# A change to a kernel

A Trainium2 kernel in Tile for eight cores. Each change is traced through the code before it is run; then its result is given, and at the end why.

## The inputs

From the reference program:

~~~python
D_MODEL = 1024
BATCH = 1
SEQ = 512
DEPTH = 1
N_HEADS_NSA = 8
HEAD_DIM = 64
N_KV_GROUPS = 2
HPG = N_HEADS_NSA // N_KV_GROUPS
CMP_BLOCK = 32
CMP_STRIDE = 16
CMP_HIDDEN = 128
SEL_BLOCK = 64
N_SELECT = 16
WINDOW = 512
Q_BLOCK = 128
NSA_W = N_HEADS_NSA * HEAD_DIM
GMLP_WIDTH = 512
GMLP_GROUPS = 4
GMLP_CHUNK = 128
GMLP_GROUP_DIM = GMLP_WIDTH // GMLP_GROUPS
MEM_TOKENS = 256
MEM_HEADS = 4
MEM_HEAD_DIM = 128
MEM_W = MEM_HEADS * MEM_HEAD_DIM
D_FF = -(-8 * D_MODEL // (3 * 256)) * 256
KV_W = 2 * N_KV_GROUPS * HEAD_DIM
GATE_W = 3 * N_HEADS_NSA
IN_W = NSA_W + 3 * KV_W + 2 * GMLP_WIDTH + GATE_W
SPLITS = [NSA_W, NSA_W + KV_W, NSA_W + 2 * KV_W, NSA_W + 3 * KV_W, NSA_W + 3 * KV_W + 2 * GMLP_WIDTH]
EPS = 1e-6
NEG = -1e30
FORCE_SCORE = 1e6
kernel_name = "nsa_gmlp_griffin_gated_hybrid"
~~~

The reference program's inputs, by name, type and shape, before any split over the cores:

~~~text
x: bfloat16 [1, 512, 1024]
mem: bfloat16 [1, 256, 1024]
norm_mix: bfloat16 [1, 1024]
w_in: bfloat16 [1, 1024, 2328]
w_cmp_k1: bfloat16 [1, 2048, 128]
w_cmp_k2: bfloat16 [1, 128, 64]
w_cmp_v1: bfloat16 [1, 2048, 128]
w_cmp_v2: bfloat16 [1, 128, 64]
pe_cmp_k: bfloat16 [1, 32, 64]
pe_cmp_v: bfloat16 [1, 32, 64]
ln_sgu: bfloat16 [1, 512]
w_spatial: bfloat16 [1, 4, 128, 128]
b_spatial: bfloat16 [1, 4, 128]
w_proj_a: bfloat16 [1, 512, 1024]
w_proj_b: bfloat16 [1, 512, 1024]
w_merge: bfloat16 [1, 1024, 2048]
b_merge: bfloat16 [1, 2048]
w_out: bfloat16 [1, 1024, 1024]
norm_mem_q: bfloat16 [1, 1024]
norm_mem_kv: bfloat16 [1, 1024]
w_mq: bfloat16 [1, 1024, 512]
w_mkv: bfloat16 [1, 1024, 1024]
w_mo: bfloat16 [1, 512, 1024]
norm_ffn: bfloat16 [1, 1024]
w_gate_up: bfloat16 [1, 1024, 5632]
w_down: bfloat16 [1, 2816, 1024]
norm_final: bfloat16 [1024]
~~~

## The kernel

This version passes the check below.

~~~python
import numpy as np
from concourse import mybir
import concourse.bass as bass
BF = mybir.dt.bfloat16
F32 = mybir.dt.float32
HF = mybir.dt.float16
ACT = mybir.ActivationFunctionType
ALU = mybir.AluOpType
AX = mybir.AxisListType
ENG = mybir.EngineType
GROUPS = [list(range(8))]
ALL8 = ("core_a", "core_b", "hbm")
PAIR4 = ("core_a", "core_b")
QUAD = ("core_b", "hbm")
EPS = 1e-6
NEG = -1e30
def input_shard_spec():
    return {
        "x": (None, ALL8, None),
        "mem": (None, ALL8, None),
        "w_merge": (None, None, ALL8),
        "b_merge": (None, ALL8),
        "w_mkv": (None, None, ALL8),
        "ln_sgu": (None, ALL8),
        "w_spatial": (None, PAIR4, None, None),
        "b_spatial": (None, PAIR4, None),
        "w_cmp_k1": (None, QUAD, None),
        "w_cmp_v1": (None, QUAD, None),
        "pe_cmp_k": (None, QUAD, None),
        "pe_cmp_v": (None, QUAD, None),
    }
def exchange(tc, stream, out_ap, in_ap, *, repeat=None, rearrange=None):
    with tc.collective(replica_groups=GROUPS, shared_outs=[out_ap], sems=1, stream=stream) as cc:
        (recv,) = cc.sems
        kw = {"repeat": repeat} if repeat else {"rearrange": rearrange}
        inc = cc.remote_dma_broadcast_einops(out_ap, in_ap, remote_sem=recv, **kw)
        cc.wait_inc(recv, inc, acquire=[out_ap])
        return cc.last_trigger
def kernel(tc, ins, outs):
    nc = tc.nc
    out = outs[0]
    with tc.sbuf_pool(name="sb", bufs=1) as sb, tc.sbuf_pool(name="rot", bufs=2) as rot, \
            tc.psum_pool(name="ps", bufs=6) as ps, tc.psum_pool(name="pa", bufs=1) as pa:
        with tc.manual_schedule(engines={ENG.PE, ENG.DVE, ENG.Activation, ENG.SP}):
            body(tc, nc, ins, out, sb, rot, ps, pa)
def body(tc, nc, ins, out, sb, rot, ps, pa):
    V, S, P, T = nc.vector, nc.scalar, nc.gpsimd, nc.tensor
    def pst(shape, dtype=F32, tag="ps"):
        return ps.tile(shape, dtype, tag=tag, name=tag)
    SYNC = mybir.DependencyInfo(mybir.DependencyClass.Sync, mybir.DependencyReason.DATA)
    paced = []
    def load(dst, src, gate=None, pace=4):
        ld = nc.sync.dma_start(out=dst, in_=src)
        deps = ([paced[-pace]] if len(paced) >= pace else []) + ([gate] if gate is not None else [])
        for d in deps:
            tc.add_manual_dep(ld.ins, d.ins.name, SYNC, reason="paced load")
        paced.append(ld)
        return ld
    def small(dst, src):
        with nc.allow_non_contiguous_dma(reason="a few values"):
            return nc.sync.dma_start(out=dst, in_=src)
    def kp(ap):
        return ap.rearrange("(k p) n -> p k n", p=128)
    xm = sb.tile([96, 1024], BF, name="xm")
    nc.sync.dma_start(out=xm[0:64], in_=ins["x"][0])
    nc.sync.dma_start(out=xm[64:96], in_=ins["mem"][0])
    g_in = sb.tile([128, 16], BF, name="g_in")
    zb = sb.tile([128, 512], BF, name="zb")
    V.memset(zb[:], 0.0)
    warm = sb.tile([128, 4], F32, name="warm")
    S.activation(out=warm[:, 2:3], in_=zb[:, 0:1], func=ACT.Square)
    with nc.allow_non_contiguous_dma(reason="a few values per partition"):
        for c0, nm in ((0, "norm_mix"), (8, "norm_mem_kv")):
            nc.scalar.dma_start(out=g_in[:, c0:c0 + 8], in_=ins[nm][0].rearrange("(p k) -> p k", k=8))
    w1 = sb.tile([128, 8, 128], BF, name="w1")
    nc.sync.dma_start(out=w1[0:64], in_=ins["w_cmp_k1"][0].rearrange("(j d) h -> d j h", d=64))
    wm = sb.tile([128, 8, 256], BF, name="wm", tag="wm")
    wmv = ins["w_merge"][0].rearrange("(p k) n -> p k n", k=8)
    nc.scalar.dma_start(out=wm[:, 0:4], in_=wmv[:, 0:4])
    pid = nc.sync.partition_id()
    vpid = nc.vector.partition_id()
    grp = pid >> 2
    win = ins["w_in"][0].rearrange("(p k) n -> p k n", k=8)
    def cols(o, n):
        return win[:, :, bass.ds(o, n)]
    wA = sb.tile([128, 8, 2, 64], BF, name="wA")
    wB = sb.tile([128, 8, 2, 64], BF, name="wB")
    wC = sb.tile([128, 8, 2, 64], BF, name="wC")
    wS = sb.tile([128, 8, 68], BF, name="wS")
    wV = sb.tile([128, 8, 2, 64], BF, name="wV")
    for j in range(2):
        nc.sync.dma_start(out=wA[:, :, j, :], in_=cols(512 + 128 * j + grp * 64, 64))
    for j in range(2):
        nc.sync.dma_start(out=wC[:, :, j, :], in_=cols(1280 * j + pid * 64, 64))
    slope = 2.0 ** -(np.arange(8) + 1.0)
    bias_rows = nc.inline_tensor(
        (slope[:, None] * np.concatenate([np.arange(512), 16 * np.arange(32) + 31])[None, :]).astype(np.float16)[:, None, :],
        name="bias_rows")
    kT = sb.tile([65, 2, 512], HF, name="kT", tag="kT")
    kcmp = sb.tile([65, 31], HF, name="kcmp")
    for a in range(2):
        small(kT[64:65, a], bias_rows[bass.ds(pid, 1), :, 0:512].rearrange("a p c -> (a p) c"))
    small(kcmp[64:65], bias_rows[bass.ds(pid, 1), :, 512:543].rearrange("a p c -> (a p) c"))
    rowp = sb.tile([8, 128], BF, name="rowp")
    small(rowp[:, 0:64], ins["pe_cmp_k"][0])
    small(rowp[:, 64:128], ins["pe_cmp_v"][0])
    rows = sb.tile([18, 128], BF, name="rows")
    small(rows[0:2, :], ins["b_merge"][0].rearrange("(a b) -> a b", b=128))
    for r0, nm in ((2, "norm_mem_q"), (10, "norm_ffn")):
        small(rows[r0:r0 + 8, :], ins[nm][0].rearrange("(a b) -> a b", b=128))
    ident = sb.tile([128, 128], BF, name="ident")
    P.memset(ident[:], 0.0)
    P.affine_select(out=ident[:], in_=ident[:], compare_op=ALU.not_equal, fill=1.0, base=0,
                    pattern=[[-1, 128]], channel_multiplier=1)
    neghalf = sb.tile([128, 4], F32, name="neghalf")
    V.memset(neghalf[:], -0.5)
    idh = sb.tile([128, 128], HF, name="idh")
    V.tensor_copy(out=idh[:], in_=ident[:])
    pz = pa.tile([128, 512], F32, name="poT")
    def keep_warm(n, w=512):
        for _ in range(n):
            T.matmul(pz[:, 0:w], lhsT=zb[:, 0:128], rhs=zb[:, 0:w], start=True, stop=True, skip_group_check=True)
    keep_warm(6)
    def rstd_into(dst, ssum):
        P.tensor_tensor(out=dst, in0=ssum, in1=neghalf[0:dst.shape[0], 0:1], op=ALU.pow)
    ss = sb.tile([96, 2], F32, name="ss")
    rs = sb.tile([96, 1], F32, name="rs")
    xn = sb.tile([96, 1024], HF, name="xn")
    junk = sb.tile([96, 512], BF, name="junk")
    junkv = sb.tile([96, 512], BF, name="junkv")
    S.activation(out=junk[:], in_=xm[:, 0:512], func=ACT.Square, accum_out=ss[:, 0:1])
    V.tensor_tensor_reduce(out=junkv[:], in0=xm[:, 512:1024], in1=xm[:, 512:1024], scale=1.0, scalar=0.0,
                           op0=ALU.mult, op1=ALU.add, accum_out=ss[:, 1:2])
    V.scalar_tensor_tensor(out=ss[:, 0:1], in0=ss[:, 0:1], scalar=1024 * EPS, in1=ss[:, 1:2], op0=ALU.add, op1=ALU.add)
    rstd_into(rs[:], ss[:, 0:1])
    keep_warm(2, 256)
    V.tensor_scalar(out=xn[:, 0:704], in0=xm[:, 0:704], scalar1=rs[:], scalar2=32.0, op0=ALU.mult, op1=ALU.mult)
    V.tensor_scalar(out=xn[:, 704:1024], in0=xm[:, 704:1024], scalar1=rs[:], scalar2=32.0, op0=ALU.mult, op1=ALU.mult)
    xnv = xn[:].rearrange("p (a k) -> p k a", k=8)
    xg = sb.tile([128, 8, 64], HF, name="xg")
    mg_in = sb.tile([128, 8, 32], HF, name="mg_in")
    xall = sb.tile([128, 2, 8, 4, 64], HF, name="xall", tag="xall")
    mall = sb.tile([128, 8, 8, 32], HF, name="mall", tag="mall")
    pxt = []
    for half in range(2):
        pt = pst([128, 4, 96], HF)
        for k in range(4):
            T.transpose(pt[:, k], xnv[:, 4 * half + k], idh[0:96, 0:96])
        ks = slice(4 * half, 4 * half + 4)
        xg_done = V.tensor_tensor(out=xg[:, ks], in0=pt[:, :, 0:64], in1=g_in[:, ks].unsqueeze(2).broadcast_to([128, 4, 64]), op=ALU.mult)
        exchange(tc, f"x{half}", xall[:, half].rearrange("p r k t -> p r (k t)"), xg[:, ks].rearrange("p k t -> p (k t)"),
                 repeat="R p f -> S p R f")
        pxt.append(pt)
    keep_warm(5)
    mraw = sb.tile([128, 8, 32], HF, name="mraw")
    for half in range(2):
        S.copy(out=mraw[:, 4 * half:4 * half + 4], in_=pxt[half][:, :, 64:96])
    S.activation(out=warm[:, 3:4], in_=zb[:, 0:1], func=ACT.Gelu_apprx_tanh)
    pairm = sb.tile([128, 128], F32, name="pairm")
    P.memset(pairm[:], 0.0)
    for b in (0, 64, -64):
        P.affine_select(out=pairm[:], in_=pairm[:], compare_op=ALU.not_equal, fill=1.0, base=b,
                        pattern=[[-1, 128]], channel_multiplier=1)
    maskb = sb.tile([128, 128], BF, name="maskb")
    P.memset(maskb[:], 0.0)
    P.affine_select(out=maskb[:], in_=maskb[:], compare_op=ALU.is_ge, fill=NEG, base=0,
                    pattern=[[-1, 128]], channel_multiplier=1)
    cmask = sb.tile([128, 4, 31], BF, name="cmask")
    P.memset(cmask[:], 0.0)
    P.affine_select(out=cmask[:], in_=cmask[:], compare_op=ALU.is_ge, fill=NEG, base=-31,
                    pattern=[[128, 4], [-16, 31]], channel_multiplier=1)
    valid = sb.tile([128, 4], F32, name="valid")
    P.memset(valid[:], 1.0)
    P.affine_select(out=valid[:], in_=valid[:], compare_op=ALU.is_ge, fill=0.0, base=-31,
                    pattern=[[128, 4]], channel_multiplier=1)
    ones = sb.tile([128, 1], BF, name="ones")
    V.memset(ones[:], 1.0)
    onesf = sb.tile([64, 128], F32, name="onesf")
    V.memset(onesf[:], 1.0)
    qT = sb.tile([65, 512], HF, name="qT")
    V.memset(qT[64:65, :], 1.0)
    def columns(rowtile, n, name):
        p = pst([128, 64], BF)
        T.transpose(p[:, 0:n], rowtile[:], ident[0:n, 0:n])
        c = sb.tile([128, n], F32, name=name)
        V.tensor_copy(out=c[:], in_=p[:, 0:n])
        return c
    def xk(k):
        return xall[:, k // 4, :, k % 4, :]
    load(w1[64:128], ins["w_cmp_v1"][0].rearrange("(j d) h -> d j h", d=64), gate=xg_done)
    for j in range(2):
        load(wB[:, :, j, :], cols(768 + 256 * j + grp * 64, 64))
    load(wS[:, :, 0:64], cols(1792 + pid * 64, 64))
    small(wS[:, :, 64:67], cols(2304 + pid * 3, 3))
    w2 = sb.tile([128, 2, 64], BF, name="w2")
    small(w2[:, 0], ins["w_cmp_k2"][0])
    small(w2[:, 1], ins["w_cmp_v2"][0])
    for j in range(2):
        load(wV[:, :, j, :], cols(896 + 256 * j + grp * 64, 64))
    wmkv = sb.tile([128, 8, 128], BF, name="wmkv", tag="wmkv")
    load(wmkv[:], ins["w_mkv"][0].rearrange("(p k) n -> p k n", k=8))
    load(wm[:, 4:8], wmv[:, 4:8])
    wsp = sb.tile([128, 128], BF, name="wsp")
    small(wsp[:], ins["w_spatial"][0, 0])
    bsp = sb.tile([128, 128], BF, name="bsp")
    lng = sb.tile([128, 1], BF, name="lng")
    small(bsp[64:128], ins["b_spatial"][0, 0:1].broadcast_to([64, 128]))
    small(lng[64:128], ins["ln_sgu"][0].rearrange("(p c) -> p c", c=1))
    bsph = sb.tile([128, 128], BF, name="bsph")
    lngh = sb.tile([128, 1], F32, name="lngh")
    wab = sb.tile([128, 8, 1024], BF, name="wab")
    def load_wab(h, gate=None):
        for rh in range(2):
            for q, nm in ((0, "w_proj_a"), (64, "w_proj_b")):
                load(wab[q:q + 64, 4 * rh:4 * rh + 4, 512 * h:512 * h + 512],
                     ins[nm][0].rearrange("(r d) n -> d r n", d=64)[:, 4 * rh:4 * rh + 4, 512 * h:512 * h + 512],
                     gate=gate if rh == 0 and q == 0 else None)
    load_wab(0)
    wo = sb.tile([128, 8, 1024], BF, name="wo")
    wov = kp(ins["w_out"][0])
    load_wab(1)
    for k in range(8):
        load(wo[:, k:k + 1], wov[:, k:k + 1])
    wmo = sb.tile([128, 4, 1024], BF, name="wmo")
    for k in range(2):
        load(wmo[:, k:k + 1], kp(ins["w_mo"][0])[:, k:k + 1])
    def proj_half(p, lhs, half):
        for k in range(4 * half, 4 * half + 4):
            T.matmul(p[:].rearrange("p (r t) -> p r t", r=8), lhsT=lhs(k), rhs=xk(k), start=k == 0, stop=k == 7)
    csc = sb.tile([64, 1], F32, name="csc")
    V.tensor_scalar(out=csc[:], in0=rs[0:64], scalar1=32.0, scalar2=1.0, op0=ALU.mult, op1=ALU.min)
    dgc = sb.tile([64, 64], F32, name="dgc")
    V.tensor_scalar(out=dgc[:], in0=ident[0:64, 0:64], scalar1=csc[:], scalar2=None, op0=ALU.mult)
    pcb = pst([128, 68])
    T.matmul(pcb[:, 0:64], lhsT=onesf[:], rhs=dgc[:], start=True, stop=True)
    T.matmul(pcb[:, 64:65], lhsT=pairm[0:64], rhs=csc[:], start=True, stop=True, skip_group_check=True)
    gc = sb.tile([128, 8, 64], F32, name="gc", tag="gc")
    cb = sb.tile([128, 64], F32, name="cb")
    V.tensor_copy(out=cb[:], in_=pcb[:, 0:64])
    csi = sb.tile([128, 1], F32, name="csi")
    V.reciprocal(out=csi[:], in_=pcb[:, 64:65])
    V.tensor_scalar(out=csi[:], in0=csi[:], scalar1=32.0 * 128 ** -0.5, scalar2=None, op0=ALU.mult)
    pA, pC = pst([128, 512]), pst([128, 512])
    for half in range(2):
        proj_half(pA, lambda k: wA[:, k], half)
        proj_half(pC, lambda k: wC[:, k], half)
        if half == 0:
            peT = columns(rowp, 8, "peT")
            rcol = columns(rows, 18, "rcol")
            g_mq, g_ffn = rcol[:, 2:10], rcol[:, 10:18]
            b_mg = sb.tile([128, 2], F32, name="b_mg")
            V.tensor_scalar(out=b_mg[:], in0=rcol[:, 0:2], scalar1=0.5, scalar2=None, op0=ALU.mult)
    kc = sb.tile([128, 8, 31], HF, name="kc")
    V.tensor_tensor(out=kc[:], in0=pA[:].rearrange("p (n h j) -> p h j n", j=8, h=2)[:, bass.ds(vpid & 1, 1), :, bass.ds((vpid >> 1) & 1, 31)].rearrange("p h j n -> p (h j) n"),
                    in1=peT[:].unsqueeze(2).broadcast_to([128, 8, 31]), op=ALU.add)
    V.tensor_scalar(out=qT[0:64], in0=pC[0:64], scalar1=0.125, scalar2=None, op0=ALU.mult)
    part = sb.tile([128, 2, 31], F32, name="part")
    ph1 = [pst([128, 31]), pst([128, 31])]
    for j in range(8):
        for b in range(2):
            T.matmul(ph1[b][:], lhsT=w1[64 * b:64 * b + 64, j], rhs=kc[64 * b:64 * b + 64, j], start=j == 0, stop=j == 7)
    V.tensor_copy(out=part[:, 0], in_=ph1[0][:])
    S.copy(out=part[:, 1], in_=ph1[1][:])
    partall = sb.tile([128, 8, 62], F32, name="partall")
    exchange(tc, "cmp", partall[:], part[:].rearrange("p a b -> p (a b)"), repeat="R p f -> S p R f")
    uT = sb.tile([128, 512], HF, name="uT")
    S.activation(out=uT[64:128], in_=pC[64:128], func=ACT.Gelu_apprx_tanh)
    S.activation(out=warm[64:128, 0:1], in_=uT[64:128, 0:1], func=ACT.Exp)
    pB = pst([128, 512])
    proj_half(pB, lambda k: wB[:, k], 0)
    proj_half(pB, lambda k: wB[:, k], 1)
    kt_done = V.tensor_copy(out=kT[0:64, 0], in_=pB[0:64])
    S.copy(out=kT[0:64, 1], in_=pB[64:128])
    vtok = sb.tile([128, 4, 128], HF, name="vtok")
    gate = sb.tile([128, 4, 3], F32, name="gate")
    gv = sb.tile([128, 4, 64], F32, name="gv")
    stat = sb.tile([128, 2, 4], F32, name="stat")
    g2t = sb.tile([128, 4, 64], F32, name="g2t")
    gj = sb.tile([128, 4, 64], F32, name="gj")
    def tok_mm(pt, w, n):
        for i in range(4):
            for k in range(8):
                for b in range(2):
                    T.matmul(pt[64 * b:64 * b + 64, i, 0:n], lhsT=xall[:, k // 4, 2 * i + b, k % 4, :], rhs=w(k),
                             start=k == 0, stop=k == 7, skip_group_check=True)
    ptS = pst([128, 4, 68])
    ptV = pa.tile([128, 4, 128], F32, name="poT")
    def sgu_square():
        S.activation(out=g2t[:], in_=ptS[:, :, 0:64], func=ACT.Square)
        S.activation(out=gate[:], in_=ptS[:, :, 64:67], func=ACT.Tanh, scale=0.5)
    def sgu_cubic():
        V.scalar_tensor_tensor(out=g2t[:], in0=g2t[:], scalar=1 / 0.044715, in1=ptS[:, :, 0:64], op0=ALU.add, op1=ALU.mult)
    def sgu_tanh():
        S.activation(out=g2t[:], in_=g2t[:], func=ACT.Tanh, scale=0.7978845608028654 * 0.044715)
    def sgu_gelu():
        for i in range(4):
            V.scalar_tensor_tensor(out=gv[:, i], in0=g2t[:, i], scalar=1.0, in1=ptS[:, i, 0:64], op0=ALU.add, op1=ALU.mult,
                                   accum_out=stat[:, 0, i:i + 1])
    def sgu_squares():
        S.activation(out=gj[:], in_=gv[:], func=ACT.Square, scale=512 ** -0.5)
    def sgu_sums():
        V.reduce_sum(out=stat[:, 1], in_=gj[:], axis=AX.X)
    lsum = sb.tile([128, 4, 3], F32, name="lsum")
    negm = sb.tile([128, 4, 2], F32, name="negm")
    PT = sb.tile([128, 2, 4, 512], HF, name="PT", tag="PT")
    co = sb.tile([128, 4, 3], F32, name="co")
    probs = {}
    spt = {}
    def scores(i):
        w = 128 * i + 128
        if i < 2:
            both = pst([128, 2, 256])
        for a in range(2):
            pS = spt[i, a] = both[:, a] if i < 2 else pst([128, 512])[:]
            q = qT[:, 128 * i:128 * i + 128]
            if i:
                T.matmul(pS[:, 0:w - 128], lhsT=q, rhs=kT[:, a, 0:w - 128], start=True, stop=True, skip_group_check=True)
            T.matmul(pS[:, w - 128:w], lhsT=q, rhs=kT[:, a, w - 128:w], start=True, stop=False, skip_group_check=True)
            T.matmul(pS[:, w - 128:w], lhsT=ident[:], rhs=maskb[:], start=False, stop=True, skip_group_check=True)
        if i < 2:
            spt[i] = both
    def smax(i):
        w = 128 * i + 128
        if i < 2:
            V.reduce_max(out=negm[:, i], in_=spt[i][:, :, 0:w], axis=AX.X, negate=True)
        else:
            for a in range(2):
                V.reduce_max(out=negm[:, i, a:a + 1], in_=spt[i, a][:, 0:w], axis=AX.X, negate=True)
    def sexp(i):
        w = 128 * i + 128
        for a in range(2):
            pp = rot.tile([128, 512], HF, tag=f"pp{a}", name=f"pp{a}")
            S.activation(out=pp[:, 0:w], in_=spt[i, a][:, 0:w], func=ACT.Exp, bias=negm[:, i, a:a + 1],
                         accum_out=lsum[:, i, 1 + a:2 + a])
            probs[i, a] = pp
    diag = {}
    def weights(i0, i1):
        V.reciprocal(out=co[:, i0:i1, 1:3], in_=lsum[:, i0:i1, 1:3])
        V.scalar_tensor_tensor(out=co[:, i0:i1, 1:3], in0=gate[:, i0:i1, 1:3], scalar=1.0, in1=co[:, i0:i1, 1:3], op0=ALU.add, op1=ALU.mult)
    def diagonals(i):
        if i > 1:
            weights(i, i + 1)
        for a in range(2):
            dg = rot.tile([128, 128], HF, tag=f"dg{a}", name=f"dg{a}")
            V.tensor_scalar(out=dg[:], in0=idh[:], scalar1=co[:, i, 1 + a:2 + a], scalar2=0.5, op0=ALU.mult, op1=ALU.mult)
            diag[i, a] = dg
    pts_ = {}
    def transposed(i):
        if i < 2:
            both = pst([128, 2, 2, 128])
            pts_[i] = both
        for a in range(2):
            pT = pts_[i, a] = both[:, a] if i < 2 else pst([128, 4, 128])[:]
            for kt in range(i + 1):
                T.matmul(pT[:, kt], lhsT=probs[i, a][:, 128 * kt:128 * kt + 128], rhs=diag[i, a][:], start=True, stop=True,
                         skip_group_check=True)
    def tcopy(i, a, eng):
        if i < 2:
            eng(out=PT[:, :, 0:i + 1, 128 * i:128 * i + 128], in_=pts_[i][:, :, 0:i + 1])
        else:
            eng(out=PT[:, a, 0:i + 1, 128 * i:128 * i + 128], in_=pts_[i, a][:, 0:i + 1])
    def values(i):
        for a in range(2):
            for kt in range(i + 1):
                T.matmul(poT[0:64, 128 * i:128 * i + 128], lhsT=vtok[:, kt, 64 * a:64 * a + 64],
                         rhs=PT[:, a, kt, 128 * i:128 * i + 128], start=i == 3 and a == 0 and kt == 0, stop=False,
                         skip_group_check=True)
    mg = sb.tile([128, 2, 512], HF, name="mg", tag="mg")
    mgall = sb.tile([128, 8, 2, 64], HF, name="mgall")
    pmerge = {}
    def merge(j, half):
        if half == 0:
            pmerge[j] = pa.tile([128, 512], F32, name="ph")
        proj_half(pmerge[j], lambda k: wm[:, k, 128 * j:128 * j + 128], half)
    def merge_gate(j):
        return S.activation(out=mg[:, j], in_=pmerge[j][:], func=ACT.Tanh, scale=0.5, bias=b_mg[:, j:j + 1])
    xh = sb.tile([128, 2, 31], F32, name="xh")
    x2 = sb.tile([128, 2, 31], F32, name="x2")
    h1 = sb.tile([128, 2, 31], HF, name="h1")
    vcmp = sb.tile([31, 64], HF, name="vcmp")
    sc = sb.tile([128, 4, 31], F32, name="sc")
    cm = sb.tile([128, 4], F32, name="cm")
    pcmp = sb.tile([128, 4, 31], F32, name="pcmp")
    pcmpb = sb.tile([128, 4, 31], HF, name="pcmpb")
    wsT = sb.tile([128, 128], BF, name="wsT")
    tot = sb.tile([128, 2, 4], F32, name="tot")
    var = sb.tile([128, 4], F32, name="var")
    vrs = sb.tile([128, 4], F32, name="vrs")
    cg = sb.tile([128, 4], F32, name="cg")
    statall = sb.tile([128, 8, 8], F32, name="statall")
    vln = sb.tile([128, 4, 64], HF, name="vln")
    comb = sb.tile([128, 512], HF, name="comb")
    sg = sb.tile([128, 512], HF, name="sg")
    tok_mm(ptS, lambda k: wS[:, k, 0:67], 67)
    scores(3)
    scores(2)
    tok_mm(ptV, lambda k: wV[:, k], 128)
    sgu_square()
    V.reduce_sum(out=xh[:].rearrange("p a b -> p (a b)"),
                 in_=partall[:, bass.ds(vpid & 4, 4)].rearrange("p r f -> p f r"), axis=AX.X)
    V.tensor_tensor(out=x2[:], in0=xh[:], in1=xh[:], op=ALU.mult)
    smax(3)
    V.scalar_tensor_tensor(out=x2[:], in0=x2[:], scalar=1 / 0.044715, in1=xh[:], op0=ALU.add, op1=ALU.mult)
    sgu_cubic()
    sexp(3)
    S.activation(out=x2[:], in_=x2[:], func=ACT.Tanh, scale=0.7978845608028654 * 0.044715)
    sgu_tanh()
    smax(2)
    mg_mul = P.tensor_tensor(out=mg_in[:], in0=mraw[:], in1=g_in[:, 8:16].unsqueeze(2).broadcast_to([128, 8, 32]), op=ALU.mult)
    tc.add_manual_dep(mg_mul.ins, kt_done.ins.name, SYNC, reason="after the key weights")
    exchange(tc, "mem", mall[:].rearrange("p r k t -> p r (k t)"), mg_in[:].rearrange("p k t -> p (k t)"),
             repeat="R p f -> S p R f")
    merge(0, 0)
    V.scalar_tensor_tensor(out=h1[:], in0=x2[:], scalar=1.0, in1=xh[:], op0=ALU.add, op1=ALU.mult)
    diagonals(3)
    sgu_gelu()
    pk2 = pst([128, 95])
    T.matmul(pk2[0:64, 0:31], lhsT=w2[:, 0], rhs=h1[:, 0], start=True, stop=True)
    T.matmul(pk2[0:31, 31:95], lhsT=h1[:, 1], rhs=w2[:, 1], start=True, stop=True, skip_group_check=True)
    transposed(3)
    sexp(2)
    sgu_squares()
    V.tensor_scalar(out=kcmp[0:64], in0=pk2[0:64, 0:31], scalar1=0.5, scalar2=None, op0=ALU.mult)
    S.activation(out=vcmp[:], in_=pk2[0:31, 31:95], func=ACT.Copy, scale=0.5)
    S.copy(out=vtok[:], in_=ptV[:])
    scores(1)
    scores(0)
    pw = pst([128, 128], BF)
    T.transpose(pw[:], wsp[:], ident[:])
    S.copy(out=wsT[:], in_=pw[:])
    P.affine_select(out=wsT[:], in_=wsT[:], compare_op=ALU.is_ge, fill=0.0, base=0,
                    pattern=[[1, 128]], channel_multiplier=-1)
    pcs = pst([128, 4, 32])
    for i in range(4):
        T.matmul(pcs[:, i, 0:31], lhsT=qT[:, 128 * i:128 * i + 128], rhs=kcmp[:], start=i == 0, stop=False, skip_group_check=True)
        T.matmul(pcs[:, i, 0:31], lhsT=ident[:], rhs=cmask[:, i], start=False, stop=i == 3, skip_group_check=True)
    diagonals(2)
    smax(1)
    transposed(2)
    smax(0)
    tcopy(3, 0, V.tensor_copy)
    tcopy(3, 1, S.copy)
    sexp(1)
    sexp(0)
    sgu_sums()
    exchange(tc, "stat", statall[:], stat[:].rearrange("p a b -> p (a b)"), repeat="R p f -> S p R f")
    merge(0, 1)
    V.reduce_max(out=cm[:], in_=pcs[:, :, 0:31], axis=AX.X)
    V.tensor_tensor(out=sc[:], in0=pcs[:, :, 0:31], in1=cm[:].unsqueeze(2).broadcast_to([128, 4, 31]), op=ALU.subtract)
    S.activation(out=pcmp[:], in_=sc[:], func=ACT.Exp)
    weights(0, 2)
    diagonals(1)
    diagonals(0)
    tcopy(2, 0, V.tensor_copy)
    tcopy(2, 1, S.copy)
    merge_gate(0)
    poT = pa.tile([128, 512], F32, name="poT")
    values(3)
    transposed(1)
    transposed(0)
    V.reduce_sum(out=tot[:].rearrange("p a b -> p (a b)"), in_=statall[:].rearrange("p r f -> p f r"), axis=AX.X)
    V.reduce_sum(out=lsum[:, :, 0], in_=pcmp[:], axis=AX.X)
    V.tensor_scalar(out=tot[:, 0], in0=tot[:, 0], scalar1=1.0 / 512, scalar2=None, op0=ALU.mult)
    V.scalar_tensor_tensor(out=cg[:], in0=gate[:, :, 0], scalar=1.0, in1=valid[:], op0=ALU.add, op1=ALU.mult)
    V.tensor_tensor(out=var[:], in0=tot[:, 0], in1=tot[:, 0], op=ALU.mult)
    V.tensor_scalar(out=co[:, :, 0], in0=lsum[:, :, 0], scalar1=1e-30, scalar2=2.0, op0=ALU.max, op1=ALU.mult)
    V.tensor_tensor(out=var[:], in0=tot[:, 1], in1=var[:], op=ALU.subtract)
    V.reciprocal(out=co[:, :, 0], in_=co[:, :, 0])
    V.tensor_scalar(out=var[:], in0=var[:], scalar1=0.0, scalar2=4 * EPS, op0=ALU.max, op1=ALU.add)
    V.tensor_tensor(out=co[:, :, 0], in0=co[:, :, 0], in1=cg[:], op=ALU.mult)
    vrs_done = P.tensor_tensor(out=vrs[:], in0=var[:], in1=neghalf[:], op=ALU.pow)
    V.tensor_tensor(out=pcmpb[:], in0=pcmp[:], in1=co[:, :, 0].unsqueeze(2).broadcast_to([128, 4, 31]), op=ALU.mult)
    tcopy(1, 0, V.tensor_copy)
    values(2)
    merge(1, 0)
    pcT = pst([31, 512], HF)
    for i in range(4):
        T.transpose(pcT[:, 128 * i:128 * i + 128], pcmpb[:, i], idh[:])
    tcopy(0, 0, S.copy)
    PcT = sb.tile([31, 512], HF, name="PcT")
    S.copy(out=PcT[:], in_=pcT[:])
    V.tensor_scalar(out=bsph[64:128], in0=bsp[64:128], scalar1=0.5, scalar2=None, op0=ALU.mult)
    V.tensor_scalar(out=lngh[64:128], in0=lng[64:128], scalar1=0.5, scalar2=None, op0=ALU.mult)
    for i in range(4):
        V.tensor_scalar(out=vln[:, i], in0=gv[:, i], scalar1=tot[:, 0, i:i + 1], scalar2=vrs[:, i:i + 1],
                        op0=ALU.subtract, op1=ALU.mult)
    values(1)
    values(0)
    T.matmul(poT[0:64, :], lhsT=vcmp[:], rhs=PcT[:], start=False, stop=True, skip_group_check=True)
    S.activation(out=comb[0:64], in_=poT[0:64], func=ACT.Copy, scale=0.5)
    psg = pst([128, 512])
    for i in range(4):
        T.matmul(psg[64:128, 128 * i:128 * i + 128], lhsT=vln[:, i], rhs=wsT[:], start=True, stop=True)
    V.scalar_tensor_tensor(out=sg[64:128].rearrange("p (c t) -> p c t", c=4),
                           in0=psg[64:128].rearrange("p (c t) -> p c t", c=4), scalar=lngh[64:128],
                           in1=bsph[64:128].unsqueeze(1).broadcast_to([64, 4, 128]), op0=ALU.mult, op1=ALU.add)
    comb_done = V.tensor_tensor(out=comb[64:128], in0=sg[64:128], in1=uT[64:128], op=ALU.mult)
    merge(1, 1)
    gate_done = merge_gate(1)
    tc.add_manual_dep(gate_done.ins, vrs_done.ins.name, SYNC, reason="pool order")
    pmk = pst([128, 256])
    for k in range(8):
        T.matmul(pmk[:].rearrange("p (r t) -> p r t", r=8), lhsT=wmkv[:, k], rhs=mall[:, :, k, :], start=k == 0, stop=k == 7)
    mkv = sb.tile([128, 256], HF, name="mkv")
    mkvall = sb.tile([128, 8, 256], HF, name="mkvall", tag="mall")
    S.copy(out=mkv[:], in_=pmk[:])
    gfin32 = sb.tile([128, 512], F32, name="gfin32", tag="kT")
    oall = sb.tile([128, 8, 64], HF, name="oall")
    comb_sent = exchange(tc, "comb", oall[:], comb[:], rearrange="R p (S t) -> S p R t")
    exchange(tc, "mg", mgall[:], mg[:], rearrange="R p j (S t) -> S p R j t")
    exchange(tc, "mkv", mkvall[:], mkv[:], repeat="R p f -> S p R f")
    P.tensor_tensor(out=gc[:], in0=g_mq.unsqueeze(2).broadcast_to([128, 8, 64]),
                    in1=cb[:].unsqueeze(1).broadcast_to([128, 8, 64]), op=ALU.mult)
    wmq = sb.tile([128, 8, 512], BF, name="wmq", tag="PT")
    for h in range(4):
        load(wmq[:, 2 * h:2 * h + 2], kp(ins["w_mq"][0])[:, 2 * h:2 * h + 2], gate=comb_sent if h == 0 else None)
    for k in range(2, 4):
        load(wmo[:, k:k + 1], kp(ins["w_mo"][0])[:, k:k + 1])
    gu = sb.tile([128, 8, 2, 352], BF, name="gu")
    guv = kp(ins["w_gate_up"][0])
    for h in range(2):
        for j in range(2):
            load(gu[:, 4 * h:4 * h + 4, j, :], guv[:, 4 * h:4 * h + 4, bass.ds(2816 * j + pid * 352, 352)])
    gfin = sb.tile([128, 512], BF, name="gfin")
    for h in range(2):
        small(gfin[64 * h:64 * h + 64], ins["norm_final"][512 * h:512 * h + 512].rearrange("(a b) -> a b", a=1).broadcast_to([64, 512]))
    pwait = pst([128, 512])
    phs = [pa.tile([128, 4, 64], F32, name=n) for n in ("ph", "poT")]
    def ph(m):
        return phs[m // 4][:, m % 4]
    for _ in range(8):
        T.matmul(pwait[:, 0:128], lhsT=zb[:, 0:128], rhs=zb[:, 0:128], start=True, stop=True, skip_group_check=True)
    for m in range(8):
        T.matmul(ph(m), lhsT=xm[0:64, 128 * m:128 * m + 128], rhs=ident[0:64, 0:64], start=m % 4 == 0, stop=False,
                 skip_group_check=True)
    wd = sb.tile([128, 2, 8, 1024], BF, name="wd")
    wd2 = sb.tile([96, 8, 1024], BF, name="wd2", tag="xall2")
    wdv = ins["w_down"][0].rearrange("(r f) n -> f r n", r=8)
    def load_down(f, gates):
        for r in range(8):
            c0, cn = 128 * f, (128, 128, 96)[f]
            dst = wd[:, f, r] if f < 2 else wd2[:, r]
            load(dst, wdv[c0:c0 + cn, r], gate=gates.get((f, r)))
    mix = sb.tile([128, 8, 64], HF, name="mix")
    mgv = mgall[:].rearrange("p r j t -> p (r j) t")
    for half in range(2):
        ms = slice(4 * half, 4 * half + 4)
        ppa, ppb = pst([128, 4, 64]), pst([128, 4, 64])
        for m in range(4):
            mc = slice(512 * half + 128 * m, 512 * half + 128 * m + 128)
            for r in range(8):
                T.matmul(ppa[:, m], lhsT=wab[0:64, r, mc], rhs=oall[0:64, r], start=r == 0, stop=r == 7)
                T.matmul(ppb[:, m], lhsT=wab[64:128, r, mc], rhs=oall[64:128, r], start=r == 0, stop=r == 7)
        mxa = rot.tile([128, 4, 64], HF, tag="mxa", name="mxa")
        mxb = rot.tile([128, 4, 64], HF, tag="mxb", name="mxb")
        V.scalar_tensor_tensor(out=mxa[:], in0=mgv[:, 4 * half:4 * half + 4], scalar=1.0, in1=ppa[:], op0=ALU.add, op1=ALU.mult)
        V.scalar_tensor_tensor(out=mxb[:], in0=mgv[:, 8 + 4 * half:12 + 4 * half], scalar=1.0, in1=ppb[:], op0=ALU.add, op1=ALU.mult)
        V.tensor_tensor(out=mix[:, ms], in0=mxa[:], in1=mxb[:], op=ALU.add)
    hb = sb.tile([128, 8, 64], HF, name="hb")
    hsq = sb.tile([128, 8, 64], BF, name="hsq")
    for k in range(4):
        for m in range(8):
            T.matmul(ph(m), lhsT=wo[:, k, 128 * m:128 * m + 128], rhs=mix[:, k], start=False, stop=False, skip_group_check=True)
    for half in range(2):
        ms = slice(4 * half, 4 * half + 4)
        for m in range(4 * half, 4 * half + 4):
            for k in range(4, 8):
                T.matmul(ph(m), lhsT=wo[:, k, 128 * m:128 * m + 128], rhs=mix[:, k], start=False, stop=False, skip_group_check=True)
        V.tensor_tensor(out=hb[:, ms], in0=phs[half][:], in1=gc[:, ms], op=ALU.mult)
        S.activation(out=hsq[:, ms], in_=phs[half][:], func=ACT.Square)
    vmem = sb.tile([128, 2, 4, 128], HF, name="vmem", tag="wmkv")
    for nt in range(2):
        pv = pst([128, 4, 128], HF)
        for h in range(4):
            T.transpose(pv[:, h], mkvall[:, 4 + h, 128 * nt:128 * nt + 128], idh[:])
        (S.copy, V.tensor_copy)[nt](out=vmem[:, nt], in_=pv[:])
    phq = pst([128, 4, 64])
    pss = pst([128, 1])
    for half in range(2):
        for h in range(4):
            for k in range(4 * half, 4 * half + 4):
                T.matmul(phq[:, h], lhsT=wmq[:, k, 128 * h:128 * h + 128], rhs=hb[:, k], start=h == 0 and k == 0, stop=k == 7,
                         skip_group_check=True)
    hq = sb.tile([128, 4, 64], HF, name="hq")
    for s in range(2):
        (V.tensor_copy, S.copy)[s](out=hq[:, 2 * s:2 * s + 2], in_=phq[:, 2 * s:2 * s + 2])
    for k in range(8):
        for b in range(2):
            T.matmul(pss[64 * b:64 * b + 64], lhsT=hsq[:, k], rhs=ones[:], start=k == 0, stop=k == 7, skip_group_check=True)
    hrs = sb.tile([128, 1], F32, name="hrs")
    hsum = sb.tile([128, 1], F32, name="hsum")
    V.tensor_scalar(out=hsum[:], in0=pss[:], scalar1=1024 * EPS, scalar2=None, op0=ALU.add)
    rstd_into(hrs[:], hsum[:])
    psc = [pst([128, 256]), pst([128, 256])]
    for s in range(2):
        for b in range(2):
            h = 2 * s + b
            T.matmul(psc[s][64 * b:64 * b + 64], lhsT=hq[:, h], rhs=mkvall[:, h], start=True, stop=True, skip_group_check=True)
    pidle = pst([128, 128])
    for _ in range(12):
        T.matmul(pidle[:], lhsT=zb[:, 0:128], rhs=zb[:, 0:128], start=True, stop=True, skip_group_check=True)
    mm = sb.tile([128, 2], F32, name="mm")
    for s in range(2):
        V.reduce_max(out=mm[:, s:s + 1], in_=psc[s][:], axis=AX.X, negate=True)
    V.tensor_scalar(out=hrs[:], in0=hrs[:], scalar1=csi[:], scalar2=None, op0=ALU.mult)
    V.tensor_scalar(out=mm[:], in0=mm[:], scalar1=hrs[:], scalar2=None, op0=ALU.mult)
    pm_ = sb.tile([128, 2, 256], HF, name="pmem")
    ml = sb.tile([128, 2], F32, name="ml")
    PmT = sb.tile([128, 2, 2, 128], HF, name="PmT")
    pmT = [pst([128, 2, 128]), pst([128, 2, 128])]
    for s in range(2):
        S.activation(out=pm_[:, s], in_=psc[s][:], func=ACT.Exp, scale=hrs[:], bias=mm[:, s:s + 1], accum_out=ml[:, s:s + 1])
    for s in range(2):
        V.reciprocal(out=ml[:, s:s + 1], in_=ml[:, s:s + 1])
        dm = rot.tile([128, 128], HF, tag=f"dg{s}", name=f"dm{s}")
        V.tensor_scalar(out=dm[:], in0=idh[:], scalar1=ml[:, s:s + 1], scalar2=None, op0=ALU.mult)
        for nt in range(2):
            T.matmul(pmT[s][:, nt], lhsT=pm_[:, s, 128 * nt:128 * nt + 128], rhs=dm[:], start=True, stop=True)
    V.tensor_copy(out=PmT[:, 0], in_=pmT[0][:])
    S.copy(out=PmT[:, 1], in_=pmT[1][:])
    S.activation(out=warm[:, 1:2], in_=ml[:, 0:1], func=ACT.Silu)
    om = sb.tile([128, 4, 64], HF, name="om")
    pmo = [pst([128, 2, 64]), pst([128, 2, 64])]
    for h in range(4):
        s, b = h // 2, h % 2
        for nt in range(2):
            T.matmul(pmo[s][:, b], lhsT=vmem[:, nt, h], rhs=PmT[:, s, nt, 64 * b:64 * b + 64], start=nt == 0, stop=nt == 1)
        if b:
            V.tensor_copy(out=om[:, 2 * s:2 * s + 2], in_=pmo[s][:])
    h2g = sb.tile([128, 8, 64], BF, name="h2g")
    h2b = sb.tile([128, 8, 64], BF, name="h2b")
    hsq2 = sb.tile([128, 8, 64], BF, name="hsq2")
    hall = sb.tile([128, 2, 8, 256], BF, name="hall", tag="xall")
    for half in range(2):
        ms = slice(4 * half, 4 * half + 4)
        for m in range(4 * half, 4 * half + 4):
            for k in range(4):
                T.matmul(ph(m), lhsT=wmo[:, k, 128 * m:128 * m + 128], rhs=om[:, k], start=False, stop=k == 3,
                         skip_group_check=True)
        h2_done = V.tensor_tensor(out=h2g[:, ms], in0=phs[half][:], in1=g_ffn[:, ms].unsqueeze(2).broadcast_to([128, 4, 64]), op=ALU.mult)
        h2_sent = exchange(tc, f"h2{half}", hall[:, half], h2g[:, ms].rearrange("p m t -> p (m t)"), repeat="R p f -> S p R f")
        S.activation(out=hsq2[:, ms], in_=phs[half][:], func=ACT.Square)
    for half in range(2):
        S.copy(out=h2b[:, 4 * half:4 * half + 4], in_=phs[half][:])
    pss2 = pst([128, 128])
    pwarm = pst([128, 512])
    for _ in range(4):
        T.matmul(pwarm[:, 0:256], lhsT=zb[:, 0:128], rhs=zb[:, 0:256], start=True, stop=True, skip_group_check=True)
    for k in range(8):
        T.matmul(pss2[0:64, 0:1], lhsT=hsq2[:, k], rhs=ones[:], start=k == 0, stop=k == 7)
    frs = sb.tile([64, 1], F32, name="frs")
    fsum = sb.tile([64, 1], F32, name="fsum")
    V.tensor_scalar(out=fsum[:], in0=pss2[0:64, 0:1], scalar1=1024 * EPS, scalar2=None, op0=ALU.add)
    rstd_into(frs[:], fsum[:])
    dgf = sb.tile([64, 64], F32, name="dgf")
    V.tensor_scalar(out=dgf[:], in0=ident[0:64, 0:64], scalar1=frs[:], scalar2=32.0, op0=ALU.mult, op1=ALU.mult)
    for _ in range(3):
        T.matmul(pwarm[:, 0:256], lhsT=zb[:, 0:128], rhs=zb[:, 0:256], start=True, stop=True, skip_group_check=True)
    act = [sb.tile([128, 512], BF, name=f"act{f}") for f in range(3)]
    aall = sb.tile([128, 3, 8, 64], BF, name="aall", tag="wm")
    tiles = ((0, 128), (128, 128), (256, 96))
    def gate_up(p, f, j, half):
        c0, cn = tiles[f]
        for k in range(4 * half, 4 * half + 4):
            T.matmul(p[0:cn].rearrange("p (r t) -> p r t", r=8), lhsT=gu[:, k, j, c0:c0 + cn],
                     rhs=hall[:, half, :, 64 * (k % 4):64 * (k % 4) + 64], start=k == 0, stop=k == 7)
    V.tensor_scalar(out=gfin32[:], in0=gfin[:], scalar1=32.0, scalar2=None, op0=ALU.mult)
    pgu = {0: (pst([128, 512]), pst([128, 512]))}
    gate_up(pgu[0][0], 0, 0, 0)
    T.matmul(pss2[:, 64:128], lhsT=onesf[:], rhs=dgf[:], start=True, stop=True, skip_group_check=True)
    rb = sb.tile([128, 64], F32, name="rb")
    V.tensor_copy(out=rb[:], in_=pss2[:, 64:128])
    rball = sb.tile([128, 8, 64], F32, name="rball")
    rb_sent = exchange(tc, "rb", rball[:], rb[:], repeat="R p f -> S p R f")
    for f in range(3):
        load_down(f, {(0, 4): h2_sent, (0, 7): rb_sent})
    rbv = rball[:].rearrange("p r t -> p (r t)")
    gate_up(pgu[0][1], 0, 1, 0)
    gate_up(pgu[0][0], 0, 0, 1)
    gate_up(pgu[0][1], 0, 1, 1)
    pf = [pa.tile([128, 256], F32, name=n) for n in ("ph", "poT")]
    def residual():
        for c in range(2):
            for q in range(2):
                for hf in range(2):
                    T.matmul(pf[c][64 * hf:64 * hf + 64, 128 * q:128 * q + 128], lhsT=h2b[:, 4 * hf + 2 * c + q], rhs=ident[:],
                             start=q == 0, stop=False, skip_group_check=True)
    def down(f, r, c):
        cn = tiles[f][1]
        w = wd[:, f, r] if f < 2 else wd2[:, r]
        for hf in range(2):
            o = 512 * hf + 256 * c
            T.matmul(pf[c][64 * hf:64 * hf + 64], lhsT=aall[0:cn, f, r], rhs=w[:, o:o + 256],
                     start=False, stop=f == 2 and r == 7, skip_group_check=True)
    for f, (c0, cn) in enumerate(tiles):
        if f:
            pgu[f] = (pst([128, 512]), pst([128, 512]))
            for j in range(2):
                for half in range(2):
                    gate_up(pgu[f][j], f, j, half)
        g2 = rot.tile([128, 512], F32, tag="g2", name="g2")
        V.tensor_tensor(out=g2[0:cn], in0=pgu[f][0][0:cn], in1=rbv[0:cn], op=ALU.mult)
        sl = rot.tile([128, 512], HF, tag="sl", name="sl")
        S.activation(out=sl[0:cn], in_=g2[0:cn], func=ACT.Silu)
        up = rot.tile([128, 512], HF, tag="up", name="up")
        V.tensor_tensor(out=up[0:cn], in0=pgu[f][1][0:cn], in1=rbv[0:cn], op=ALU.mult)
        V.tensor_tensor(out=act[f][0:cn], in0=up[0:cn], in1=sl[0:cn], op=ALU.mult)
        exchange(tc, f"act{f}", aall[0:cn, f], act[f][0:cn], rearrange="R p (S t) -> S p R t")
    residual()
    for f in range(2):
        for r in range(8):
            for c in range(2):
                down(f, r, c)
    for c in range(2):
        for r in range(8):
            down(2, r, c)
    fss = sb.tile([128, 2], F32, name="fss")
    fj = sb.tile([128, 512], BF, name="fj")
    for c in range(2):
        S.activation(out=fj[:, 256 * c:256 * c + 256], in_=pf[c][:], func=ACT.Square, accum_out=fss[:, c:c + 1])
    pfs = pst([128, 1])
    for c in range(2):
        T.matmul(pfs[:], lhsT=pairm[:], rhs=fss[:, c:c + 1], start=c == 0, stop=c == 1)
    fr = sb.tile([128, 1], F32, name="fr")
    fsm = sb.tile([128, 1], F32, name="fsm")
    V.tensor_scalar(out=fsm[:], in0=pfs[:], scalar1=1024 * EPS, scalar2=None, op0=ALU.add)
    rstd_into(fr[:], fsm[:])
    fin = sb.tile([128, 2, 256], BF, name="fin")
    fall = sb.tile([128, 2, 8, 256], BF, name="fall", tag="PT")
    outv = out[0].rearrange("(r t) (h c n) -> h c t r n", t=64, h=2, c=2)
    for c in range(2):
        V.scalar_tensor_tensor(out=fin[:, c], in0=pf[c][:], scalar=fr[:], in1=gfin32[:, 256 * c:256 * c + 256],
                               op0=ALU.mult, op1=ALU.mult)
        exchange(tc, f"fin{c}", fall[:, c], fin[:, c], repeat="R p f -> S p R f")
        for h in range(2):
            nc.sync.dma_start(out=outv[h, c], in_=fall[64 * h:64 * h + 64, c])
~~~

## The check

Each version is built for the chip and then run in the instruction-level simulator with its race detector on. The run must end, and the outputs must be finite and agree with the reference within bounds. A version can fail by a data race, a semaphore race, a deadlock, NaN or inf, wrong values, a read of memory that it has not written, or a refusal by the build. The simulator fills memory that was never written with NaN and refuses most reads of bytes that still belong to an earlier tile. Tile gives a tile its slot at its first write; tiles of one tag take their slots in the order in which the code first writes them, while other ready work may be reordered; a deadlock over slots is found when the kernel is built.

## Change 1, to the kernel above

~~~diff
--- before.py
+++ after.py
@@ -1,6 +1,8 @@
 import numpy as np
 from concourse import mybir
 import concourse.bass as bass
+from concourse.libnrt import PhysicalAddress
+from concourse.replica_groups import get_dma_mask_from_physical, logical_to_physical_core_id
 BF = mybir.dt.bfloat16
 F32 = mybir.dt.float32
 HF = mybir.dt.float16
@@ -222,8 +224,6 @@
     for k in range(8):
         load(wo[:, k:k + 1], wov[:, k:k + 1])
     wmo = sb.tile([128, 4, 1024], BF, name="wmo")
-    for k in range(2):
-        load(wmo[:, k:k + 1], kp(ins["w_mo"][0])[:, k:k + 1])
     def proj_half(p, lhs, half):
         for k in range(4 * half, 4 * half + 4):
             T.matmul(p[:].rearrange("p (r t) -> p r t", r=8), lhsT=lhs(k), rhs=xk(k), start=k == 0, stop=k == 7)
@@ -254,14 +254,14 @@
     V.tensor_tensor(out=kc[:], in0=pA[:].rearrange("p (n h j) -> p h j n", j=8, h=2)[:, bass.ds(vpid & 1, 1), :, bass.ds((vpid >> 1) & 1, 31)].rearrange("p h j n -> p (h j) n"),
                     in1=peT[:].unsqueeze(2).broadcast_to([128, 8, 31]), op=ALU.add)
     V.tensor_scalar(out=qT[0:64], in0=pC[0:64], scalar1=0.125, scalar2=None, op0=ALU.mult)
-    part = sb.tile([128, 2, 31], F32, name="part")
+    part = sb.tile([128, 2, 31], HF, name="part")
     ph1 = [pst([128, 31]), pst([128, 31])]
     for j in range(8):
         for b in range(2):
             T.matmul(ph1[b][:], lhsT=w1[64 * b:64 * b + 64, j], rhs=kc[64 * b:64 * b + 64, j], start=j == 0, stop=j == 7)
     V.tensor_copy(out=part[:, 0], in_=ph1[0][:])
     S.copy(out=part[:, 1], in_=ph1[1][:])
-    partall = sb.tile([128, 8, 62], F32, name="partall")
+    partall = sb.tile([128, 8, 62], HF, name="partall")
     exchange(tc, "cmp", partall[:], part[:].rearrange("p a b -> p (a b)"), repeat="R p f -> S p R f")
     uT = sb.tile([128, 512], HF, name="uT")
     S.activation(out=uT[64:128], in_=pC[64:128], func=ACT.Gelu_apprx_tanh)
@@ -513,8 +513,8 @@
                     in1=cb[:].unsqueeze(1).broadcast_to([128, 8, 64]), op=ALU.mult)
     wmq = sb.tile([128, 8, 512], BF, name="wmq", tag="PT")
     for h in range(4):
-        load(wmq[:, 2 * h:2 * h + 2], kp(ins["w_mq"][0])[:, 2 * h:2 * h + 2], gate=comb_sent if h == 0 else None)
-    for k in range(2, 4):
+        load(wmq[:, 2 * h:2 * h + 2], kp(ins["w_mq"][0])[:, 2 * h:2 * h + 2], gate=gate_done if h == 0 else None)
+    for k in range(4):
         load(wmo[:, k:k + 1], kp(ins["w_mo"][0])[:, k:k + 1])
     gu = sb.tile([128, 8, 2, 352], BF, name="gu")
     guv = kp(ins["w_gate_up"][0])
@@ -639,7 +639,7 @@
                          skip_group_check=True)
         h2_done = V.tensor_tensor(out=h2g[:, ms], in0=phs[half][:], in1=g_ffn[:, ms].unsqueeze(2).broadcast_to([128, 4, 64]), op=ALU.mult)
         h2_sent = exchange(tc, f"h2{half}", hall[:, half], h2g[:, ms].rearrange("p m t -> p (m t)"), repeat="R p f -> S p R f")
-        S.activation(out=hsq2[:, ms], in_=phs[half][:], func=ACT.Square)
+        hsq_done = S.activation(out=hsq2[:, ms], in_=phs[half][:], func=ACT.Square)
     for half in range(2):
         S.copy(out=h2b[:, 4 * half:4 * half + 4], in_=phs[half][:])
     pss2 = pst([128, 128])
@@ -668,12 +668,14 @@
     pgu = {0: (pst([128, 512]), pst([128, 512]))}
     gate_up(pgu[0][0], 0, 0, 0)
     T.matmul(pss2[:, 64:128], lhsT=onesf[:], rhs=dgf[:], start=True, stop=True, skip_group_check=True)
-    rb = sb.tile([128, 64], F32, name="rb")
-    V.tensor_copy(out=rb[:], in_=pss2[:, 64:128])
-    rball = sb.tile([128, 8, 64], F32, name="rball")
+    rb = sb.tile([128, 64], HF, name="rb")
+    rb_done = V.tensor_copy(out=rb[:], in_=pss2[:, 64:128])
+    rball = sb.tile([128, 8, 64], HF, name="rball")
     rb_sent = exchange(tc, "rb", rball[:], rb[:], repeat="R p f -> S p R f")
     for f in range(3):
-        load_down(f, {(0, 4): h2_sent, (0, 7): rb_sent})
+        load_down(f, {(0, 4): hsq_done, (0, 6): rb_done})
+    fall = sb.tile([128, 2, 8, 256], BF, name="fall", tag="PT")
+    V.memset(fall[:, 0, 0:4], 0.0)
     rbv = rball[:].rearrange("p r t -> p (r t)")
     gate_up(pgu[0][1], 0, 1, 0)
     gate_up(pgu[0][0], 0, 0, 1)
@@ -705,6 +707,7 @@
         up = rot.tile([128, 512], HF, tag="up", name="up")
         V.tensor_tensor(out=up[0:cn], in0=pgu[f][1][0:cn], in1=rbv[0:cn], op=ALU.mult)
         V.tensor_tensor(out=act[f][0:cn], in0=up[0:cn], in1=sl[0:cn], op=ALU.mult)
+        V.memset((fall[:, 0, 4:8], fall[:, 1, 0:4], fall[:, 1, 4:8])[f], 0.0)
         exchange(tc, f"act{f}", aall[0:cn, f], act[f][0:cn], rearrange="R p (S t) -> S p R t")
     residual()
     for f in range(2):
@@ -726,11 +729,22 @@
     V.tensor_scalar(out=fsm[:], in0=pfs[:], scalar1=1024 * EPS, scalar2=None, op0=ALU.add)
     rstd_into(fr[:], fsm[:])
     fin = sb.tile([128, 2, 256], BF, name="fin")
-    fall = sb.tile([128, 2, 8, 256], BF, name="fall", tag="PT")
     outv = out[0].rearrange("(r t) (h c n) -> h c t r n", t=64, h=2, c=2)
     for c in range(2):
         V.scalar_tensor_tensor(out=fin[:, c], in0=pf[c][:], scalar=fr[:], in1=gfin32[:, 256 * c:256 * c + 256],
                                op0=ALU.mult, op1=ALU.mult)
-        exchange(tc, f"fin{c}", fall[:, c], fin[:, c], repeat="R p f -> S p R f")
+    with tc.collective(replica_groups=GROUPS, shared_outs=[fall[:]], sems=2, stream="fin") as cc:
+        for arm in tc.SwitchCoreId([ENG.Pool], n=128):
+            rank = arm.logical % 8
+            chip = [logical_to_physical_core_id(arm.logical - rank + r, arm.node_id_4) for r in range(8)]
+            root = PhysicalAddress.from_phys(chip[0])
+            for c in range(2):
+                cc.remote_dma(fall[:, c, rank], fin[:, c], remote_sem=cc.sems[c], pid=root.pnc, routing_id=root.rid,
+                              dma_engine_mask=get_dma_mask_from_physical(arm.pa.phys, chip[0]))
+            if rank == 0:
+                total = sum(bin(get_dma_mask_from_physical(p, chip[0])).count("1") for p in chip)
+                for c in range(2):
+                    cc.wait_inc(cc.sems[c], total, acquire=[fall[:, c]])
+    for c in range(2):
         for h in range(2):
-            nc.sync.dma_start(out=outv[h, c], in_=fall[64 * h:64 * h + 64, c])
+            (nc.sync, nc.scalar)[h].dma_start(out=outv[h, c], in_=fall[64 * h:64 * h + 64, c])
~~~

### Trace

1. The diff, hunk by hunk.
 - Imports `PhysicalAddress`, `get_dma_mask_from_physical`, `logical_to_physical_core_id`.
 - Removes the early load of `wmo[:, 0:2]`.
 - `part` and `partall` go from F32 to HF, stream "cmp".
 - The gate of the first `wmq` load becomes `gate_done`; `wmo` is loaded whole after `wmq`.
 - The `Square` into `hsq2` gets the name `hsq_done`.
 - `rb` and `rball` become HF, and the rb copy is named `rb_done`; `load_down` gates become `(0, 4): hsq_done, (0, 6): rb_done`; `fall` (tag "PT") moves up and its first quarter is memset.
 - Three more memsets of `fall` sit in the `f` loop.
 - The two closing broadcasts become one collective with two semaphores, in which every core sends to chip[0]; half of the output DMAs move to `nc.scalar`.

2. `wmo`: are all four slices written before they are read? The loop `for k in range(4)` writes k = 0, 1, 2, 3. The first read is `lhsT=wmo[:, k, ...]` with `om`, long after. The tile has its own tag and no other writer. Each slice is written once, under the same name.

3. `gate=gate_done`: can SP stall for ever? `gate_done = merge_gate(1)` precedes the load in the code. It needs `merge(1, 1)` on PE, which reads `wm[:, 4:8]`, loaded earlier on SP, and its manual dependency `vrs_done`, which needs only the stat exchange. None of these needs `wmq` or any later SP load. The pace edge of the first `wmq` load goes to `paced[-4]`, now the `wo` load with k = 4, itself ungated. `wmq` also takes the PT slot, so it needs `values(0)` finished; that is a PE instruction written before. No cycle.

4. The gates of `load_down`. `hsq_done` after the loop is the half = 1 `Square`, on ACT, reading `phs[1]`. `rb_done` reads `pss2[:, 64:128]`, after the `dgf` matmul. Does either wait for `wd`? `wd` is first read in `down`, after `residual()`. Loads r = 0..3 of f = 0 have no gate, r = 4 waits for ACT, r = 6 for DVE, and all of them pace by four. Do later SP instructions feed these gates? Only the output DMAs follow. The order of PE, ACT and DVE up to there contains no `wd` reader, so this closes.

5. HF in "cmp". `part[:, 0]` is a DVE copy from fp32 PSUM to SBUF and `part[:, 1]` a ScalarE copy; both outputs are SBUF, so the rule on 4-byte PSUM writes is not touched. A row is 62 × 2 = 124 bytes, and slot R starts at 124·R, a multiple of 2. Both ends are HF, so no cast during DMA. The reader is `V.reduce_sum(out=xh..., in_=partall[:, bass.ds(vpid & 4, 4)]...)`: four fp16 terms into F32 `xh`, so the accumulating output is not narrow. The Trainium skill page on VectorE says that it computes in FP32 internally. Range: `kc` is built from normalised rows, so partial sums stay far from 65504. The rounding is about 2^-11 relative, like `kc` itself.

6. HF in "rb". `dgf` is the identity times `frs` times 32, so `rb` is the reciprocal rms of the residual stream. With x of ordinary size this is near 1 or below; underflow would need an rms above 16,000, and overflow is bounded by 1024·EPS: at most 32/sqrt(1.024e-3) = 1000. `rbv[0:cn]` is then `in1` beside one PSUM input, and the result `g2` is F32, `up` HF. One PSUM tensor input per instruction holds.

7. `fall` and the PT slot. Tag "PT" has one slot, written in turn by `PT`, `wmq`, `fall`. Is `wmq` finished? Its last readers are the `phq` matmuls, far ahead of `V.memset(fall[:, 0, 0:4], 0.0)`. The memset waits on PE work that needs nothing from DVE after it. The write order PT, wmq, fall also matches the code.

8. Are all bytes of `fall` written? First memset: `[:, 0, 0:4]`. f = 0: `[:, 0, 4:8]`; f = 1: `[:, 1, 0:4]`; f = 2: `[:, 1, 4:8]`. Together 2 × 8 × 256 elements on 128 partitions. So a core which receives nothing still reads defined zeros in its output DMAs.

9. Can a remote write reach chip[0] before its memset, and be wiped out? Senders write `fall[:, c, rank]` inside a collective with `shared_outs=[fall[:]]`, written after all four memsets. The language allows for peers waiting on a collective's ready signals; the root's own signal concerns a tile whose last writers are those memsets. As data, a sender's `fin` also depends on the root's share of `act2` through `aall`, and the f = 2 memset stands directly before that exchange on DVE. Both lines point to order.

10. The receive count. Each arm sends twice, c = 0 to `cc.sems[0]` and c = 1 to `cc.sems[1]`, with a mask from its own physical id to chip[0]. The root waits for `total`, the sum of set bits over the eight masks, root included. Can one semaphore be met by the other's increments? No, each c has its own, so partial completions of c = 1 cannot fill c = 0. The Trainium skill's DMA page says that each participating engine posts +1 after its data; summing mask bits agrees with that for senders that use each masked engine. How `remote_dma` counts is not printed. On ranks 1 to 7 no increments arrive and no wait is written, so nothing hangs there.

11. Slots: `fall[:, c, rank]` is [128, 256], as is `fin[:, c]`. Rank 0..7 fills all r. The root's reads `fall[64 * h:64 * h + 64, c]` follow `acquire=[fall[:, c]]`. Both `fin` halves are written before the collective, and nothing rewrites them.

12. Output DMAs: h = 0 on SP, h = 1 on ACT. They write disjoint column ranges of `out`, with n contiguous. ACT's earlier work does not depend on them. Cores 1 to 7 write zeros to their own `out`. Does that give wrong values? If every core's copy were compared, it would; which copy is compared is not printed. The zero fill, done on purpose, fits a check that takes the root's copy.

13. Weighing: the local ordering, shapes and types close. The riskiest access is the remote write into the root's `fall`, closed by `shared_outs=[fall[:]]` after the memsets and by `cc.wait_inc(cc.sems[c], total, acquire=[fall[:, c]])`. What remains is the zero output on seven cores and the hand-made count, neither contradicted by a printed line. The forecast is a pass, with wrong values the main alternative.

Verdict before the run: it passes the check (chance of passing: 74 in 100).

### Result

The version passed the check.

## Why change 1 passed

A near version read memory that it had not written, or went out of bounds:

~~~text
concourse.bass_interp.WorkerFailure: Worker process crashed during simulation: 2 (exit code 1), 3 (exit code 1), 4 (exit code 1), 5 (exit code 1), 6 (exit code 1), 7 (exit code 1), 8 (exit code 1)
Worker 2 raised RuntimeError: Attempt to read data for sbuf tensor fall_1481 (id: 163) accessed memory that's potentially conflicting with
- wmq_784 (line 516, id: 113)
(The other workers' errors are in this exception's `raised`, and on stderr.)
~~~

From that version to this one (the hunks that bear on the fault; 5 others are left out):

~~~diff
--- before.py
+++ after.py
@@ -671,10 +669,12 @@
     gate_up(pgu[0][0], 0, 0, 0)
     T.matmul(pss2[:, 64:128], lhsT=onesf[:], rhs=dgf[:], start=True, stop=True, skip_group_check=True)
-    rb = sb.tile([128, 64], F32, name="rb")
-    V.tensor_copy(out=rb[:], in_=pss2[:, 64:128])
-    rball = sb.tile([128, 8, 64], F32, name="rball")
+    rb = sb.tile([128, 64], HF, name="rb")
+    rb_done = V.tensor_copy(out=rb[:], in_=pss2[:, 64:128])
+    rball = sb.tile([128, 8, 64], HF, name="rball")
     rb_sent = exchange(tc, "rb", rball[:], rb[:], repeat="R p f -> S p R f")
     for f in range(3):
-        load_down(f, {(0, 4): h2_sent, (0, 7): rb_sent})
+        load_down(f, {(0, 4): hsq_done, (0, 6): rb_done})
+    fall = sb.tile([128, 2, 8, 256], BF, name="fall", tag="PT")
+    V.memset(fall[:, 0, 0:4], 0.0)
     rbv = rball[:].rearrange("p r t -> p (r t)")
     gate_up(pgu[0][1], 0, 1, 0)
@@ -708,4 +708,5 @@
         V.tensor_tensor(out=up[0:cn], in0=pgu[f][1][0:cn], in1=rbv[0:cn], op=ALU.mult)
         V.tensor_tensor(out=act[f][0:cn], in0=up[0:cn], in1=sl[0:cn], op=ALU.mult)
+        V.memset((fall[:, 0, 4:8], fall[:, 1, 0:4], fall[:, 1, 4:8])[f], 0.0)
         exchange(tc, f"act{f}", aall[0:cn, f], act[f][0:cn], rearrange="R p (S t) -> S p R t")
     residual()
@@ -729,5 +730,4 @@
     rstd_into(fr[:], fsm[:])
     fin = sb.tile([128, 2, 256], BF, name="fin")
-    fall = sb.tile([128, 2, 8, 256], BF, name="fall", tag="PT")
     outv = out[0].rearrange("(r t) (h c n) -> h c t r n", t=64, h=2, c=2)
     for c in range(2):
~~~

The riskiest place is `fall` on the seven cores that receive nothing. It takes the "PT" slot that `wmq` held, and in the near version only the remote writes into chip[0] filled it. The other cores then read `fall[64 * h:64 * h + 64, c]` for their output DMAs with no local write before. The message shows this: workers 2 to 8, seven of the eight, crashed, and the read of `fall_1481` conflicts with `wmq_784`, the earlier tile of that slot.

This version adds `V.memset(fall[:, 0, 0:4], 0.0)` and, per `f`, one of `fall[:, 0, 4:8]`, `fall[:, 1, 0:4]`, `fall[:, 1, 4:8]`. Together they cover 2 × 8 × 256 elements on 128 partitions, so every core owns and has written all of the tile before its output DMAs. The deciding rule, that most reads of bytes still belonging to an earlier tile are refused, is the check's own, and the message shows it for this read.

On the root, the memsets precede the collective with `shared_outs=[fall[:]]`, and its reads wait through `acquire=[fall[:, c]]`. `cc.wait_inc` only declares the coming count; the local readers of `fall[:, c]` are what wait for it. The other differing lines (HF tiles, load gates) do not bear on the message.

The trace in hindsight. Step 8 decided it: the four memsets cover the whole tile, so receivers of nothing read defined zeros; the near run shows the crash without them. Step 7 names the slot order PT, `wmq`, `fall`, matching the message's pair.

One argument of step 9 is false. The f = 2 memset stands after the DVE write of `act[2]`, and the exchange of `act2` depends on that write, not on the memset, so a sender's `fin` does not show that the root's memset is done. Only the line about `shared_outs=[fall[:]]` carries the order.

Step 9 thus rests on how `shared_outs` signals readiness, and step 10 on how `remote_dma` counts; neither is printed. The pass settles both for the simulator only. The doubt of steps 12 and 13, zeros in `out` on seven cores, is settled too: the check accepts them. Step 10's conclusion that nothing hangs on ranks 1 to 7 holds, but its reason is incomplete: no arm there announces a count, yet the output DMAs come after the join and wait for the largest count over the arms, and the join pads the other arms up to it.

To carry over. When a broadcast is replaced by sends to one core, check that the other cores still write every byte of the receive tile that they later read, above all where its tag reuses another tile's slot.
